# A change to a kernel

A Trainium2 kernel in raw Bass. Each change is traced through the code before it is run; then its result is given, and at the end why.

## The inputs

From the reference program:

~~~python
D_MODEL = 1024
BATCH = 1
SEQ = 256
DEPTH = 1
DEC_BATCH = 8
DEC_SEQ = 4
PAST_LEN = 2048
PAGE_SIZE = 128
A_HEADS = 8
A_HEAD_DIM = 64
A_WIDTH = A_HEADS * A_HEAD_DIM
DILATED = ((128, 1), (512, 4), (2048, 16))
WIN_MAX = max(w for w, _ in DILATED)
QB = 128
POOL_WINDOWS = (2, 4, 8, 16)
POOL_GROUPS = len(POOL_WINDOWS)
B_WIDTH = D_MODEL - A_WIDTH
POOL_GROUP_DIM = B_WIDTH // POOL_GROUPS
POOL_STATE = max(POOL_WINDOWS) - 1
MIX_IN = 3 * A_WIDTH + B_WIDTH
MIX_OUT = A_WIDTH + B_WIDTH
N_MEM = 256
X_HEADS = 4
X_HEAD_DIM = D_MODEL // X_HEADS
X_WIDTH = X_HEADS * X_HEAD_DIM
N_EXPERTS = 32
TOP_K = 4
D_FF = D_MODEL
SWIGLU_LIMIT = 7.0
SWIGLU_ALPHA = 1.702
MOE_BLOCK = 128
N_BUCKETS = 32
REL_MAX_DIST = WIN_MAX
RMS_EPS = 1e-6
NEG = -1e30
kernel_name = 'hybrid_dilated_pool_moe_decode_step'
_drawn_inputs = setup_inputs
def setup_inputs(seed: int = 0) -> dict:
    key = jax.random.key(seed)
    ks = iter(jax.random.split(key, 32))
    def nrm(shape, scale=1.0):
        return jax.random.normal(next(ks), shape, jnp.float32) * scale
    def gain(shape):
        return 1.0 + nrm(shape, 0.05)
    lb = min(WIN_MAX, PAST_LEN)
    return {
        'x_prompt': nrm((BATCH, SEQ, D_MODEL)),
        'x_sample': nrm((DEC_BATCH, DEC_SEQ, D_MODEL)),
        'cache_k_win': nrm((DEPTH, DEC_BATCH, lb, A_HEADS, A_HEAD_DIM)),
        'cache_v_win': nrm((DEPTH, DEC_BATCH, lb, A_HEADS, A_HEAD_DIM)),
        'state_pool': nrm((DEPTH, DEC_BATCH, POOL_STATE, B_WIDTH)),
        'cache_mem_k': nrm((DEPTH, DEC_BATCH, N_MEM, X_HEADS, X_HEAD_DIM)),
        'cache_mem_v': nrm((DEPTH, DEC_BATCH, N_MEM, X_HEADS, X_HEAD_DIM)),
        'mem_prompt': nrm((BATCH, N_MEM, D_MODEL)),
        'rel_bias': nrm((N_BUCKETS, A_HEADS), 0.5),
        'g_mix': gain((DEPTH, D_MODEL)),
        'w_in': nrm((DEPTH, D_MODEL, MIX_IN), D_MODEL ** -0.5),
        'w_pool': nrm((DEPTH, POOL_GROUPS, POOL_GROUP_DIM, POOL_GROUP_DIM), POOL_GROUP_DIM ** -0.5),
        'pool_scale': gain((DEPTH, B_WIDTH)),
        'w_out': nrm((DEPTH, MIX_OUT, D_MODEL), MIX_OUT ** -0.5),
        'g_mem': gain((DEPTH, D_MODEL)),
        'g_x': gain((DEPTH, D_MODEL)),
        'w_xq': nrm((DEPTH, D_MODEL, X_WIDTH), D_MODEL ** -0.5),
        'w_xk': nrm((DEPTH, D_MODEL, X_WIDTH), D_MODEL ** -0.5),
        'w_xv': nrm((DEPTH, D_MODEL, X_WIDTH), D_MODEL ** -0.5),
        'w_xo': nrm((DEPTH, X_WIDTH, D_MODEL), X_WIDTH ** -0.5),
        'g_ff': gain((DEPTH, D_MODEL)),
        'w_router': nrm((DEPTH, D_MODEL, N_EXPERTS), D_MODEL ** -0.5),
        'b_router': nrm((DEPTH, N_EXPERTS), 0.01),
        'w_gate_up': nrm((DEPTH, N_EXPERTS, D_MODEL, 2 * D_FF), D_MODEL ** -0.5),
        'b_gate_up': nrm((DEPTH, N_EXPERTS, 2 * D_FF), 0.01),
        'w_down': nrm((DEPTH, N_EXPERTS, D_FF, D_MODEL), D_FF ** -0.5),
        'b_down': nrm((DEPTH, N_EXPERTS, D_MODEL), 0.01),
        'g_final': gain((D_MODEL,)),
    }
def setup_inputs(seed=0):
    import zlib
    import numpy as np
    out = dict(_drawn_inputs(seed))
    spreads = {}
    factors = {'g_x': 3.142, 'b_gate_up': 8.0, 'b_down': 8.0}
    for name, (base, spread) in spreads.items():
        noise = np.random.default_rng([zlib.crc32(name.encode()), seed]).standard_normal(out[name].shape)
        drawn = base * np.exp(spread * noise) if base else spread * noise
        out[name] = __import__('jax').numpy.asarray(drawn.astype(out[name].dtype))
    for name, factor in factors.items():
        out[name] = (out[name] * factor).astype(out[name].dtype)
    return out
~~~

## The kernel

This version passes the check below. Parts that the changes do not touch are left out, as marked.

~~~python
import math
from contextlib import ExitStack
import concourse.bass as bass
import numpy as np
from concourse import mybir
P = 128
D = 1024
KC = D // P
SEQ, DEC_B, DEC_T = 256, 8, 4
NS = DEC_B * DEC_T
T = SEQ + NS
TOK = [(0, P), (P, P), (SEQ, NS)]
PAST = 2048
HEADS, HD = 8, 64
AW = HEADS * HD
# ... lines 16 to 41 left out
def constants():
# ... lines 43 to 51 left out
    window += [bias_rows(128 + t - r, np.where(r >= t, 0.0, NEG)) for t in range(DEC_T)]
    key_t = np.arange(NS) % DEC_T
    fresh = [bias_rows(t - key_t, 0.0) for t in range(DEC_T)]
    kb, kt = np.arange(NS)[:, None] // DEC_T, np.arange(NS)[:, None] % DEC_T
    qb, qt = np.arange(NS)[None, :] // DEC_T, np.arange(NS)[None, :] % DEC_T
    fresh_mask = np.where((kb == qb) & (kt <= qt), np.where(kt == qt, math.log(3.0), 0.0), NEG)
    first = np.array([[1.0 / min(i + 1, w) for i in range(16)] for w in POOLW])
    n = np.arange(NTAB)
    col = np.arange(AW)
    own = ((p[:, None] // 32 == p[:, None] // 8 % 4) & (p[:, None] % 8 == col[None, :] // HD)).astype(np.float32)
    diag = np.concatenate([own, (p[:, None] // 32 == np.arange(DEC_T)[None, :]).astype(np.float32)], 1)
# ... lines 63 to 79 left out
def build(nc, i, o):
    f32, bf16, u32, i32 = mybir.dt.float32, mybir.dt.bfloat16, mybir.dt.uint32, mybir.dt.int32
    ALU, ACT, AX = mybir.AluOpType, mybir.ActivationFunctionType, mybir.AxisListType
    ds = bass.ds
    ctx = ExitStack()
    with ctx:
        def sb(name, shape, dt=f32):
            return ctx.enter_context(nc.sbuf_tensor(name, shape, dt))
        def sem(name):
            return ctx.enter_context(nc.semaphore(name))
        toep_dram = nc.dram_tensor("toep_dram", (HEADS, TOEP), f32, kind="Internal").ap()
# ... lines 91 to 98 left out
        att = sb("att", [P, 10112])
# ... lines 100 to 112 left out
        kwin = [wf[:, 4608 * s:4608 * s + 4608].rearrange("p (s n) -> p s n", n=AW) for s in range(2)]
        kfirst = slimf[:, 3584:8192].rearrange("p (s n) -> p s n", n=AW)
        vwin = wf[:, 9216:13824].rearrange("p (s n) -> p s n", n=AW)
        prod = wf[:, 13824:15360].rearrange("p (s n) -> p s n", n=AW)
        prod_first = slimf[:, 512:2048].rearrange("p (s n) -> p s n", n=AW)
        pool_rows = slimf[0:NS, 2048:3072]
        cmem = [wf[:, 2048 * s:2048 * s + 2048].rearrange("p (m n) -> p m n", n=D) for s in range(8)]
        qn = att[:, 0:1536].rearrange("p (t n) -> p t n", n=AW)
        kn = att[:, 1536:3072].rearrange("p (t n) -> p t n", n=AW)
        vn = att[:, 3072:4608].rearrange("p (t n) -> p t n", n=AW)
        qkvn = att[:, 0:4608].rearrange("p (c t n) -> p c t n", c=3, n=AW)
        qT = att[:, 4608:5760].rearrange("p (c n) -> p c n", n=T)
        kT = att[:, 5760:6912].rearrange("p (c n) -> p c n", n=T)
        UP = STATE + SEQ
        uP = att[:, 6912:6912 + 4 * UP].rearrange("p (g n) -> p g n", n=UP)
        bias = att[:, 8000:10048].rearrange("p (h n) -> p h n", n=SEQ)
        mvf = mv[:, :, :].rearrange("p t n -> p (t n)")
        dT = mvf[:, 0:1152].rearrange("p (g n) -> p g n", n=T)
        US = STATE + DEC_T
# ... lines 132 to 137 left out
        before = mkTf[:, 256:384]
# ... lines 139 to 144 left out
        toep_sb = att[0:HEADS, 8000:8000 + TOEP]
        anti = hn[:, 2, 788:788 + P]
        S_ = [small[:, 128 * s:128 * s + 96].rearrange("p (k t h) -> p k t h", k=3, t=DEC_T) for s in range(2)]
        bs = att[:, 10048:10048 + 64]
        bsw = sb("bsw", [P, 3, DEC_T, HEADS])
        bfr = sb("bfr", [NS, DEC_B, DEC_T, HEADS])
        pp = sb("pp", [P, 4, DEC_T, HEADS])
        pr = sb("pr", [P, 4, DEC_T, HEADS])
        fmask = sb("fmask", [NS, NS])
        cfirst = bs.rearrange("p (g n) -> p g n", n=16)
        pscale = sb("pscale", [P, 4])
        mx = small[:, 256:288]
        gm = small[:, 288:320]
        zs = small[:, 320:352]
        zz = small[:, 352:384]
# ... lines 160 to 165 stand in the diff
        ktm = [att[:, 2048 * s:2048 * s + 2048].rearrange("p (k n) -> p k n", n=NMEM) for s in range(2)]
        QB = DEC_B * (NS + DEC_T)
        qm = att[:, 4608:4608 + KC * QB]
        xown = hn[:, 0:2, :].rearrange("p t n -> p (t n)")[:, 0:D + 16]
        px = att[:, 4096:4352]
        pxT = att[:, 4608:5120].rearrange("p (m b n) -> p m b n", m=2, n=32)
        xkept = [wf[:, 12288 + 1024 * s:13312 + 1024 * s] for s in range(2)]
        logit = att[:, 4096:4192].rearrange("p (t n) -> p t n", n=EXPERTS)
        top = att[:, 4192:4216].rearrange("p (t n) -> p t n", n=8)
        idxf = att[:, 4216:4240].rearrange("p (t n) -> p t n", n=8)
        gate = sb("gate", [P, 3, TOPK])
        hot = att[:, 4240:4624].rearrange("p (t k n) -> p t k n", k=TOPK, n=EXPERTS)
        msk = att[:, 4624:4720].rearrange("p (t n) -> p t n", n=EXPERTS)
        gmat = att[:, 4720:4816].rearrange("p (t n) -> p t n", n=EXPERTS)
        posn = att[:, 4816:4912].rearrange("p (t n) -> p t n", n=EXPERTS)
        prodr = att[:, 4912:5296].rearrange("p (t k n) -> p t k n", k=TOPK, n=EXPERTS)
        gT = att[0:EXPERTS, 5336:5336 + T]
        brow = att[0:1, 5632:5664]
        cntf = att[0:1, 5664:5665]
        table = att[:, 5760:5760 + 3 * NTAB].rearrange("p (t n) -> p t n", n=NTAB)
        expert1 = att[0:96, 6260:6260 + NTAB]
        parts = att[0:96, 6912:7936].bitcast(bf16)
        braw = att[0:96, 8000:10048]
        bdn = scr[0:EXPERTS, 0:D]
        onehot = att[:, 0:192].bitcast(bf16).rearrange("p (t n) -> p t n", n=2 * CAP)
        xe = [att[:, 8000 + 1024 * s:9024 + 1024 * s].rearrange("p (k n) -> p k n", n=2 * CAP) for s in range(2)]
        gc, uc, gu, sg = (att[:, 512 * s:512 * s + 512] for s in (1, 2, 3, 4))
        aT = att[:, 2560:3072].rearrange("p (j h n) -> p j h n", j=4, h=2)
        act_ = uc
        pick = att[0:96, 3776:3808].bitcast(bf16)
        gated = att[:, 3808:4192].rearrange("p (t n) -> p t n", n=2 * CAP)
        back = [att[:, 4240:4240 + T], att[:, 4912:4912 + T]]
# ... lines 198 to 206 left out
        TURN = 7
        bank = [ctx.enter_context(nc.psum_tensor(f"bank{b}", [P, 512], f32)) for b in range(8)]
        sx_bank = bank[7]
        jobs = []
        def add(*name):
            jobs.append(name)
# ... lines 213 to 225 left out
        for t in range(DEC_T):
            add("qb", 0, t)
# ... lines 228 to 240 left out
        add("qb", 1, 0), add("qb", 1, 1)
# ... lines 242 to 244 left out
        for b in range(1, DEC_B):
            add("qb", b, 2), add("pt", b - 1)
# ... lines 247 to 250 left out
            add("qb", b, 3), add("o", b - 1), add("s", b, 0), add("s", b, 1)
            if b + 1 < DEC_B:
                add("qb", b + 1, 0), add("qb", b + 1, 1)
# ... lines 254 to 287 left out
        add("pos", 1), add("count")
        number = {name: n for n, name in enumerate(jobs)}
        assert len(number) == len(jobs)
        bank_full = [sem(f"bank_full{b}") for b in range(TURN)]
        bank_free = [sem(f"bank_free{b}") for b in range(TURN)]
        def place(name):
            n = number[name]
            return n % TURN, n // TURN
        def take(pe, *name):
            b, use = place(name)
            if use:
                pe.wait_ge(bank_free[b], use)
            return bank[b], bank_full[b]
        def product(eng, *name):
            b, use = place(name)
            eng.wait_ge(bank_full[b], use + 1)
            return bank[b], bank_free[b]
        def read_out(eng, *name):
            b, use = place(name)
            eng.wait_ge(bank_free[b], use + 1)
        loaded = {}
        def load(eng, name, out, in_):
            eng.dma_start(out, in_).then_inc(loaded[name], 16)
# ... lines 311 to 323 left out
        late_k, late_v = sem("late_k"), sem("late_v")
# ... lines 325 to 340 left out
        zpart = sem("zpart")
        zall = sem("zall")
        prob = sem("prob")
        xs_part = sem("xs_part")
        xs_full = sem("xs_full")
        qm_in = sem("qm_in")
        xmax_in = sem("xmax_in")
        xexp = sem("xexp")
        xprob = sem("xprob")
# ... lines 350 to 355 stand in the diff
        gmats = sem("gmats")
        most_in = sem("most_in")
        stored = {n: sem(f"stored_{n}") for n in ("copies", "kv", "pool", "mk", "mv", "y")}
        dve_done = sem("dve_done")
        act_done = sem("act_done")
        pool_done = sem("pool_done")
        onehot_in, pick_in, xe_in, xg_full, gc_in, uc_in, gu_in, sg_in, a_in, at_full, at_in, y_read = (
            sem(n) for n in ("onehot_in", "pick_in", "xe_in", "xg_full", "gc_in", "uc_in", "gu_in", "sg_in", "a_in", "at_full",
# ... lines 364 to 375 left out
        KEEP = PAST - DEC_T
        pieces = []
        for b in range(DEC_B):
            for src, dst in (("cache_k_win", "k_win_sample"), ("cache_v_win", "v_win_sample")):
                for h in range(2):
                    pieces.append(tuple(ap.rearrange("s h d -> (s h d)").rearrange("(c j a n) -> c a j n", c=2, a=16, j=8)[h]
                                        for ap in (o[dst][0, b, 0:KEEP], i[src][0, b, DEC_T:PAST])))
# ... lines 383 to 390 left out
        def _(sp):
# ... lines 392 to 406 left out
            def copy(n):
                for _ in range(n):
# ... lines 409 to 426 left out
            window(kfirst, i["cache_k_win"], 0, k_in[0])
# ... lines 428 to 434 left out
            skew = bass.AP(toep_dram.tensor, 0, [[1, P], [TOEP, HEADS], [1, SEQ]])
# ... lines 436 to 438 left out
            window(kwin[1], i["cache_k_win"], 1, k_in[1])
# ... lines 440 to 445 left out
            for b in range(1, DEC_B):
                if b + 1 < DEC_B:
                    sp.wait_ge(scored, b)
                    window(kwin[(b + 1) % 2], i["cache_k_win"], b + 1, k_in[(b + 1) % 2])
# ... lines 450 to 536 left out
        def _(pool):
            step = [0]
            def link(ins):
                step[0] += 1
                ins.then_inc(pool_done, 1)
                pool.wait_ge(pool_done, step[0])
            nc.gpsimd.memset(ones[:, :], 1.0).then_inc(consts, 1)
            nc.gpsimd.memset(kfirst[:, 4:8, :], 0.0).then_inc(cleared, 1)
            pool.dma_start(o["pool_sample"][0, :, 0:STATE - DEC_T, :], i["state_pool"][0, :, DEC_T:STATE, :]).then_inc(stored["pool"], 16)
            gff_rows = i["g_all"][:, 3, :].rearrange("(b k) a -> a b k", k=KC)
            for a in range(KC):
                pool.dma_start(gff[16 * a:16 * a + 16, :], gff_rows[a], allow_slow_non_contiguous=True).then_inc(gff_in, 16)
            read_out(pool, "toep")
            pool.dma_start(toep_dram[:, :], toep_sb).then_inc(toep_out, 16)
            read_out(pool, "utp")
# ... lines 552 to 558 stand in the diff
                    for c, (kp, ks) in ((1, ("k_win_prompt", "k_win_sample")), (2, ("v_win_prompt", "v_win_sample"))):
                        read_out(pool, "qkv", 0, c), read_out(pool, "qkv", 1, c), read_out(pool, "qkv", 2)
# ... lines 561 to 568 stand in the diff
                            for h in range(2):
# ... lines 570 to 575 stand in the diff
            pool.dma_start(o["mem_v_prompt"][0, 0].rearrange("(p t) h d -> p t (h d)", p=P), mv[:, :, :]).then_inc(stored["mv"], 16)
            for s in range(3):
                pool.wait_ge(loaded[f"braw{s}"], 16)
            link(nc.gpsimd.tensor_copy(parts, braw))
            for s in (1, 2):
                link(nc.gpsimd.tensor_tensor(braw[32 * s:32 * s + 32, :], braw[32 * s:32 * s + 32, :],
                                             parts[32 * s:32 * s + 32, :], ALU.subtract))
            for s in (1, 2):
# ... lines 584 to 621 left out
        def _(act):
            A = nc.scalar.activation
            step = [0]
            def link(ins):
                step[0] += 1
                ins.then_inc(act_done, 1)
                act.wait_ge(act_done, step[0])
# ... lines 629 to 635 left out
            def rows_out(t):
                for c in range(3):
                    ps, s = product(act, "qkv", t, c)
                    A(qkvn[:, c, t, :], ps[:, :], ACT.Copy, scale=HD ** -0.5 if c == 0 else 1.0).then_inc(s, 1)
            for c in range(4):
                ps, s = product(act, "u", c)
                A(uP[:, c, STATE:UP], ps[:, 0:SEQ], ACT.Copy)
                link(A(unew[:, c, :], ps[:, SEQ:T], ACT.Copy))
                A(uS[:, c, :, STATE:US], ps[:, SEQ:T].rearrange("p (b t) -> p b t", t=DEC_T), ACT.Copy).then_inc(s, 1)
            rows_out(0)
            ps, s = product(act, "toep")
            A(toep_sb, ps[0:HEADS, 0:TOEP], ACT.Copy).then_inc(s, 1)
            ps, s = product(act, "state")
            A(uS[:, :, :, 0:STATE], ps[:, 0:480].rearrange("p (g b n) -> p g b n", g=4, n=STATE), ACT.Copy).then_inc(s, 1)
            def late_rows(win, done):
                for s in range(4):
                    ins = A(win[32 * s:32 * s + 32, 8, :], win[96:128, s, :], ACT.Copy)
                ins.then_inc(done, 1)
            def late_keys(b):
                act.wait_ge(k_in[b % 2], 64 * (b // 2 + 1))
                late_rows(kwin[b % 2] if b else kfirst, late_k)
# ... lines 657 to 662 stand in the diff
                    ps, s = product(act, name, t)
                    A(dst[:, :, t0:t0 + n], ps[:, :].rearrange("p (c n) -> p c n", n=P)[:, :, 0:n], ACT.Copy).then_inc(s, 1)
            late_keys(0)
            ps, s = product(act, "qkv", 2)
            for c in range(3):
                ins = A(qrows[NS * c:NS * c + NS, :], ps[0:NS, :], ACT.Copy, scale=HD ** -0.5)
            ins.then_inc(qrows_in, 1)
            for c in range(3):
                ins = A(qkvn[0:NS, c, 2, :], ps[NS * c:NS * c + NS, :], ACT.Copy, scale=HD ** -0.5 if c == 0 else 1.0)
            ins.then_inc(s, 1)
            ps, s = product(act, "utp")
            A(pool_rows[0:STATE, 0:512], ps[0:STATE, :], ACT.Copy).then_inc(s, 1)
            ps, s = product(act, "uts")
            A(pool_rows[:, 512:1024], ps[0:NS, :], ACT.Copy).then_inc(s, 1)
            turned_in(2), turned_in(0)
            act.wait_ge(loaded["pscale"], 16)
            for g in range(4):
                ps, s = product(act, "pool", g)
                A(tb[:, 4 + g, :], ps[:, 0:T], ACT.Copy, scale=pscale[:, g:g + 1]).then_inc(s, 1)
# ... lines 682 to 687 stand in the diff
                nk = P * (UNITS[u][1] + 1)
                act.wait_ge(summed, 2 * u + 2)
                for h in range(2):
                    A(lg[u % 2][:, h, 0:nk], lg[u % 2][:, h, 0:nk], ACT.Exp, bias=stat[:, 8 + 4 * (u % 2) + h:9 + 4 * (u % 2) + h],
                      accum_out=stat[:, 10 + 4 * (u % 2) + h:11 + 4 * (u % 2) + h]).then_inc(expd, 1)
            def unit_pt(u):
                w = 2 * P * (UNITS[u][1] + 1)
                ps, s = product(act, "pt", u)
                A(pT[u % 2].rearrange("p c n -> p (c n)")[:, 0:w], ps[:, 0:w], ACT.Copy).then_inc(s, 1)
            def unit_out(u):
                hp, qt = UNITS[u]
                ps, s = product(act, "o", u)
                A(tb[:, hp, P * qt:P * qt + P], ps[:, 0:P], ACT.Copy).then_inc(s, 1)
            def fill(name):
                kind, t, h = name
                ps, s = product(act, *name)
                if kind == "trm":
                    for c in range(4):
                        ins = A(ta[:, 4 * h + c, P * t:P * t + P], ps[:, P * c:P * c + P], ACT.Copy,
                                scale=gcol[:, 1, 4 * h + c:4 * h + c + 1])
                    ins.then_inc(s, 1)
                elif kind == "mk":
                    A(hn[:, t, 512 * h:512 * h + 512], ps[:, :], ACT.Copy).then_inc(s, 1)
                elif kind == "trmk":
                    A(mkT[:, 4 * h:4 * h + 4, P * t:P * t + P], ps[:, :].rearrange("p (c n) -> p c n", n=P), ACT.Copy).then_inc(s, 1)
                else:
                    A(mv[:, t, 512 * h:512 * h + 512], ps[:, :], ACT.Copy).then_inc(s, 1)
            def sample_exp(b):
                act.wait_ge(shifted, b + 1)
                A(pr[:, :, :, :], pp[:, :, :, :], ACT.Exp).then_inc(sexp, 1)
            def sample_out(b):
                ps, s = product(act, "pvt", b)
                c0 = SEQ + DEC_T * b
# ... lines 721 to 730 stand in the diff
                sample_exp(b - 1)
# ... lines 732 to 741 stand in the diff
            sample_out(DEC_B - 2)
            unit_out(DEC_B - 1)
            late_values(DEC_B - 1)
            sample_exp(DEC_B - 1)
            act.wait_ge(stored["mk"], 16)
            act.wait_ge(stored["pool"], 48)
            for t, (t0, n) in enumerate(TOK):
                if t == 1:
                    sample_out(DEC_B - 1)
                for part in ([("out", t, 0), ("out", t, 1)] if t < 2 else [("out", 2)]):
                    read_out(act, *part)
                root(5 + t, n, x[0:n, t, :], hn[0:n, t, :])
            def keys_in(b):
                for m in range(2):
                    ps, s = product(act, "trck", b, m, 0)
                    A(ktm[b % 2][:, 0:4, P * m:P * m + P], ps[:, :].rearrange("p (c n) -> p c n", n=P), ACT.Copy).then_inc(s, 1)
            act.wait_ge(stored["kv"], 64)
            keys_in(0), keys_in(1)
            for c in range(8):
                ps, s = product(act, "xq", c)
                A(tb[:, c, :], ps[:, 0:T], ACT.Copy, scale=XHD ** -0.5).then_inc(s, 1)
            def prompt_exp(u):
                act.wait_ge(summed, 17 + u)
                ps, _ = product(act, "xs", u)
                A(lg[u % 2][:, 0, :], ps[:, 0:256], ACT.Exp, bias=stat[:, 8 + 4 * (u % 2):9 + 4 * (u % 2)],
                  accum_out=stat[:, 10 + 4 * (u % 2):11 + 4 * (u % 2)]).then_inc(expd, 1)
                b_, _ = place(("xs", u))
                A(lg[u % 2][:, 1, :], ps[:, 256:512], ACT.Exp, bias=stat[:, 9 + 4 * (u % 2):10 + 4 * (u % 2)],
                  accum_out=stat[:, 11 + 4 * (u % 2):12 + 4 * (u % 2)]).then_inc(bank_free[b_], 1)
            def prompt_pt(u):
                ps, s = product(act, "xpt", u)
                A(pT[u % 2].rearrange("p c n -> p (c n)"), ps[:, :], ACT.Copy).then_inc(s, 1)
            def prompt_out(u):
                hp, qt = XUNITS[u]
                ps, s = product(act, "xo_", u)
                A(ta[:, 4 * hp:4 * hp + 4, P * qt:P * qt + P], ps[:, :].rearrange("p (c n) -> p c n", n=P), ACT.Copy).then_inc(s, 1)
# ... lines 778 to 790 left out
            ps, s = product(act, "xpts")
            for m in range(2):
                ins = A(pxT[:, m, :, 0:16].rearrange("p b (h t) -> p b h t", t=DEC_T),
                        ps[:, P * m:P * m + P].rearrange("p (h b t) -> p b h t", b=DEC_B, t=DEC_T), ACT.Copy)
# ... lines 795 to 797 left out
            for g in range(2):
                ps, s = product(act, "pvxt", g)
                A(ta[:, :, SEQ + 16 * g:SEQ + 16 * g + 16], ps[:, 0:128].rearrange("p (c n) -> p c n", n=16), ACT.Copy).then_inc(s, 1)
            for t in ROUTED:
                n = TOK[t][1]
                for part in ([("xo", t, 0), ("xo", t, 1)] if t < 2 else [("xo", 2)]):
                    read_out(act, *part)
                root(16 + t, n, x[0:n, t, :], hn[0:n, t, :])
                if t == 2:
                    act.wait_ge(normed, 10)
                    for c in (1, 2):
                        ins = A(hn[NS * c:NS * c + NS, 2, :], hn[0:NS, 2, :], ACT.Copy)
# ... lines 810 to 814 left out
            A(gT, bank_b[0:EXPERTS, 0:T], ACT.Copy).then_inc(gt_in, 1)
# ... lines 816 to 818 left out
            def step_(n, i, pair):
                act.wait_ge(gc_in, n + 1)
                A(sg, gc, ACT.Sigmoid, scale=1.702).then_inc(sg_in, 1)
                if i % 2:
                    act.wait_ge(back_full, pair + 1)
                    A(back[i // 2], bank_b[:, 0:T], ACT.Copy).then_inc(back_in, 1)
                act.wait_ge(at_full, n + 1)
                A(aT.rearrange("p j h n -> p (j h n)"), bank_t[:, :], ACT.Copy).then_inc(at_in, 1)
                act.wait_ge(slim_used, 8 * n + 16)
                for h in range(2):
                    ins = A(ye[i // 2][CAP * (i % 2):CAP * (i % 2) + CAP, 512 * h:512 * h + 512], bank_y[CAP * h:CAP * h + CAP, :], ACT.Copy)
# ... lines 830 to 844 left out
        def _(dve):
            V = nc.vector
            step = [0]
            def link(ins):
                step[0] += 1
                ins.then_inc(dve_done, 1)
                dve.wait_ge(dve_done, step[0])
            def inverse_root(col, n, count):
                dve.wait_ge(squares, count)
                r, v, w = stat[0:n, col:col + 1], meansq[0:n, col:col + 1], meansq[0:n, 40:41]
                V.tensor_scalar(v, v, 1.0 / D, EPS, ALU.mult, ALU.add)
                link(V.reciprocal(r, r))
                link(V.tensor_tensor(w, r, r, ALU.mult))
                link(V.tensor_tensor(w, w, v, ALU.mult))
                link(V.tensor_scalar(w, w, -0.5, 1.5, ALU.mult, ALU.add))
                link(V.tensor_tensor(r, r, w, ALU.mult))
            def norm(col, n, src, dst, count):
                inverse_root(col, n, count)
                V.tensor_scalar(dst, src, stat[0:n, col:col + 1], None, ALU.mult).then_inc(normed, 1)
            def norm_turned(t, n, count):
                norm(16 + t, n, x[0:n, t, :].rearrange("n (p k) -> n k p", k=KC), hn[0:n, t, :].rearrange("n (k p) -> n k p", p=P), count)
            def gained(name, dst, col, tiles=(0, 1, 2)):
                for t in tiles:
                    t0, n = TOK[t]
                    for h in range(2):
                        ps, s = product(dve, name, t, h)
                        V.tensor_tensor(dst[:, 4 * h:4 * h + 4, t0:t0 + n], ps[:, :].rearrange("p (c n) -> p c n", n=P)[:, :, 0:n],
                                        col[:, 4 * h:4 * h + 4].unsqueeze(2).broadcast_to([P, 4, n]), ALU.mult).then_inc(s, 1)
# ... lines 873 to 880 left out
            ps, s = product(dve, "bias_w")
            V.tensor_copy(bsw[:, :, :, :].rearrange("p k t h -> p (k t h)"), ps[:, 0:96]).then_inc(s, 1)
            ps, s = product(dve, "bias_f")
            dve.wait_ge(loaded["cfresh"], 16)
            for b in range(DEC_B):
                ins = V.tensor_tensor(bfr[:, b, :, :], ps[0:NS, 0:32].rearrange("p (t h) -> p t h", h=HEADS),
                                      fmask[:, 4 * b:4 * b + 4].unsqueeze(2).broadcast_to([NS, DEC_T, HEADS]), ALU.add)
            ins.then_inc(s, 1)
            dve.wait_ge(loaded["cfirst"], 16)
            for c in range(4):
                read_out(dve, "u", c)
            read_out(dve, "state")
            for g, w in enumerate(POOLW):
# ... lines 894 to 901 left out
                V.scalar_tensor_tensor(out=dT[:, g, 0:SEQ], in0=sp_[:, STATE:UP], scalar=1.0 / w, in1=uP[:, g, STATE:UP],
                                       op0=ALU.mult, op1=ALU.subtract)
                V.scalar_tensor_tensor(out=dT[:, g, SEQ:T].rearrange("p (b t) -> p b t", t=DEC_T), in0=ss_[:, :, STATE:US], scalar=1.0 / w,
                                       in1=uS[:, g, :, STATE:US], op0=ALU.mult, op1=ALU.subtract)
                link(V.tensor_tensor(stat[:, 40:56], sp_[:, STATE:STATE + 16], cfirst[:, g, :], ALU.mult))
# ... lines 907 to 918 left out
            def logits(u):
# ... lines 920 to 924 left out
                for h in range(2):
                    ps, s = product(dve, "s", u, h)
                    V.tensor_tensor(lg[u % 2][:, h, 0:nk], ps[:, 0:nk], bias[:, 2 * hp + h, SEQ - nk:SEQ], ALU.add).then_inc(s, 1)
                for h in range(2):
                    read_out(dve, "s", u, h)
                    c = 8 + 4 * (u % 2) + h
                    V.tensor_reduce(stat[:, c:c + 1], lg[u % 2][:, h, 0:nk], AX.X, ALU.max, negate=True).then_inc(summed, 1)
            def share(u, n, nk):
                c = 10 + 4 * (u % 2)
                link(V.reciprocal(stat[:, c:c + 2], stat[:, c:c + 2]))
                V.tensor_tensor(lg[u % 2][:, :, 0:nk], lg[u % 2][:, :, 0:nk],
                                stat[:, c:c + 2].unsqueeze(2).broadcast_to([P, 2, nk]), ALU.mult).then_inc(scaled, 1)
            def shift(b):
                dve.wait_ge(gmax, b + 1)
                s = S_[b % 2]
                V.tensor_tensor(pp[:, 0:3, :, :].rearrange("p k t h -> p k (t h)"), s.rearrange("p k t h -> p k (t h)"),
                                gm.unsqueeze(1).broadcast_to([P, 3, 32]), ALU.subtract)
# ... lines 942 to 944 left out
            def sums(b):
                dve.wait_ge(sexp, b + 1)
                V.tensor_reduce(zs, pr[:, :, :, :].rearrange("p k t h -> p (t h) k"), AX.X, ALU.add).then_inc(zpart, 1)
            def shares(b):
                dve.wait_ge(zall, b + 1)
                link(V.reciprocal(zz, zz))
                V.tensor_tensor(pr[:, :, :, :].rearrange("p k t h -> p k (t h)"), pr[:, :, :, :].rearrange("p k t h -> p k (t h)"),
                                zz.unsqueeze(1).broadcast_to([P, 4, 32]), ALU.mult).then_inc(prob, 1)
            def keep(b):
                if b:
                    b_, use = place(("pvt", b - 1))
                    dve.wait_ge(bank_full[b_], use + 1)
                else:
                    dve.wait_ge(loaded["diag"], 16)
                ps, s = product(dve, "pv", b)
# ... lines 960 to 974 stand in the diff
                ps, s = product(dve, "fresh", h)
# ... lines 976 to 982 stand in the diff
                read_out(dve, "fresh", h)
            largest_score(0)
            for t in range(2):
                norm(3 + t, P, hn[:, t, :], hn[:, t, :], 4 + t)
            dve.wait_ge(loaded["toep"], 16)
            for g in range(4):
                b_, use = place(("pool", g))
                dve.wait_ge(bank_full[b_], use + 1)
            logits(0)
            for b in range(1, DEC_B):
# ... lines 993 to 999 stand in the diff
                        (shift, sums, shares)[t](b - 1)
                    if b >= 2 and t == 0:
                        keep(b - 2)
                    if t == 2:
                        logits(b)
                largest_score(b)
            dve.wait_ge(expd, 2 * DEC_B)
            share(DEC_B - 1, DEC_B, P * (UNITS[DEC_B - 1][1] + 1))
# ... lines 1008 to 1012 left out
            def residual(name, t, halves=(0, 1)):
                if t < 2:
                    n = P
                    for h in halves:
                        ps, s = product(dve, name, t, h)
# ... lines 1018 to 1020 left out
                ps, s = product(dve, name, 2)
                for part in range(2):
                    for h in range(2):
                        dst = x[0:NS, 2, 512 * h:512 * h + 512]
                        g = NS * (2 * part + h)
                        ins = V.tensor_tensor(dst, dst, ps[g:g + NS, :], ALU.add)
                    if part == 0:
# ... lines 1028 to 1035 left out
            def keys_in(b):
                for m in range(2):
                    ps, s = product(dve, "trck", b, m, 1)
# ... lines 1039 to 1041 left out
            for c in range(8):
                read_out(dve, "xq", c)
                V.tensor_copy(qm[:, QB * c:QB * c + QB].rearrange("p (b n) -> p b n", b=DEC_B)[:, :, 0:DEC_T],
                              tb[:, c, SEQ:T].rearrange("p (b t) -> p b t", t=DEC_T)).then_inc(qm_in, 1)
            def xmax(u):
# ... lines 1047 to 1049 left out
                ps, _ = product(dve, "xs", u)
                c = 8 + 4 * (u % 2)
                V.tensor_reduce(stat[:, c:c + 2], ps[:, :].rearrange("p (h n) -> p h n", n=NMEM), AX.X, ALU.max, negate=True).then_inc(summed, 1)
            def xshare(u):
                read_out(dve, "xs", u)
# ... lines 1055 to 1065 left out
            V.tensor_reduce(stat[:, 40:41], sx_bank[:, 0:NMEM], AX.X, ALU.max, negate=True).then_inc(xmax_in, 1)
# ... lines 1067 to 1069 left out
            V.tensor_scalar(px, px, stat[:, 41:42], None, ALU.mult).then_inc(xprob, 1)
# ... lines 1071 to 1073 left out
            for g in range(2):
                for h in range(2):
                    ps, s = product(dve, "pvx", g, h)
                    V.tensor_tensor(xkept[g][:, 512 * h:512 * h + 512], ps[:, :], xown[:, 512 * h:512 * h + 512], ALU.mult).then_inc(s, 1)
            def largest(t):
                n = TOK[t][1]
                ps, s = product(dve, "route", t)
                V.tensor_copy(logit[0:n, t, :], ps[0:n, 0:EXPERTS]).then_inc(s, 1)
                read_out(dve, "route", t)
# ... lines 1083 to 1085 left out
                link(V.tensor_tensor(hot[0:n, t], iota[0:n, 0:EXPERTS].unsqueeze(1).broadcast_to([n, TOPK, EXPERTS]),
                                     idxf[0:n, t, 0:TOPK].unsqueeze(2).broadcast_to([n, TOPK, EXPERTS]), ALU.is_equal))
                V.tensor_reduce(msk[0:n, t, :], hot[0:n, t].rearrange("p k e -> p e k"), AX.X, ALU.add).then_inc(hots, 1)
            def slots(t):
                n = TOK[t][1]
                ps, s = product(dve, "pos", t)
                V.tensor_copy(posn[0:n, t, :], ps[0:n, 0:EXPERTS]).then_inc(s, 1)
                read_out(dve, "pos", t)
                link(V.scalar_tensor_tensor(out=table[0:n, t, 0:EXPERTS], in0=posn[0:n, t, :], scalar=FAR, in1=msk[0:n, t, :],
                                            op0=ALU.add, op1=ALU.mult))
# ... lines 1096 to 1120 left out
            ps, s = product(dve, "count")
            link(V.tensor_reduce(cntf, ps[0:1, 0:EXPERTS], AX.X, ALU.max))
# ... lines 1123 to 1125 left out
            def evac_xe(half, buf, bk=bank_x):
                V.tensor_tensor(xe[buf][:, 4 * half:4 * half + 4, :], bk[:, :].rearrange("p (k n) -> p k n", n=2 * CAP),
                                gff[:, 4 * half:4 * half + 4].unsqueeze(2).broadcast_to([P, 4, 2 * CAP]), ALU.mult).then_inc(xe_in, 1)
            dve.wait_ge(loaded["expert"], 16)
            V.tensor_scalar(pick, ones[0:96, 0:CAP], expert1[:, 0:1], None, ALU.mult).then_inc(pick_in, 1)
# ... lines 1131 to 1135 left out
            for t, (t0, n) in enumerate(TOK):
                link(V.tensor_scalar(stat[0:n, 20 + t:21 + t], top[0:n, t, 0:1], -1.0, None, ALU.mult))
# ... lines 1138 to 1144 left out
            for t, (t0, n) in enumerate(TOK):
                link(V.reciprocal(stat[0:n, 24 + t:25 + t], stat[0:n, 24 + t:25 + t]))
                link(V.tensor_scalar(gate[0:n, t, :], gate[0:n, t, :], stat[0:n, 24 + t:25 + t], None, ALU.mult))
                link(V.tensor_tensor(prodr[0:n, t], hot[0:n, t], gate[0:n, t, :].unsqueeze(2).broadcast_to([n, TOPK, EXPERTS]), ALU.mult))
                V.tensor_reduce(gmat[0:n, t, :], prodr[0:n, t].rearrange("p k e -> p e k"), AX.X, ALU.add).then_inc(gmats, 1)
            crowd = dve.value_load(most[0:1, 0:1], min_val=0, max_val=T)
            dve.sem_inc(z_read, 1)
            def add_back(pair, q, last=False):
                t, h = BACK[q]
                dve.wait_ge(z_read, 5 * (pair + 1) + q + 1)
                dve.wait_ge(z_full, 5 * (pair + 1) + q + 1)
# ... lines 1156 to 1164 left out
                if last and q in (1, 2, 4):
                    dve.wait_ge(z_read, 5 * (pair + 1) + q + 2)
                    dve.sem_inc(xsum, 1)
            def step_(n, e, i, pair):
                if i % 2:
                    for t, (t0, m) in enumerate(TOK):
                        for a in range(2):
                            ins = V.tensor_scalar(gated[0:m, t, CAP * a:CAP * a + CAP], iota[0:m, 0:CAP], table[0:m, t, ds(n + a - 1, 1)],
                                                  gmat[0:m, t, ds(e + a - 1, 1)], ALU.is_equal, ALU.mult)
                    ins.then_inc(gated_in, 1)
                else:
                    add_back(pair - 1, 0)
# ... lines 1177 to 1181 left out
                V.scalar_tensor_tensor(out=gu, in0=uc, scalar=1.0, in1=gc, op0=ALU.add, op1=ALU.mult).then_inc(gu_in, 1)
                dve.wait_ge(gu_in, n + 1)
                dve.wait_ge(sg_in, n + 1)
                V.tensor_tensor(act_.rearrange("p (j i) -> p i j", j=4), gu.rearrange("p (i j) -> p i j", j=4),
                                sg.rearrange("p (i j) -> p i j", j=4), ALU.mult).then_inc(a_in, 1)
                V.tensor_scalar(pick, ones[0:96, 0:CAP], expert1[:, ds(n + 1, 1)], None, ALU.mult).then_inc(pick_in, 1)
# ... lines 1188 to 1191 left out
                for q in ((1, 2), (3, 4))[i % 2]:
                    add_back(pair - 1, q)
# ... lines 1194 to 1196 left out
            with dve.If(crowd > CAP):
# ... lines 1198 to 1201 left out
                for q in range(5):
                    add_back(STEPS // 2 - 1, q, last=True)
            with dve.Else():
                for q in range(5):
                    add_back(EXPERTS // 2 - 1, q, last=True)
            dve.wait_ge(loaded["gfin"], 16)
            for c, t in enumerate(LAST):
                n = TOK[t][1]
                inverse_root(32 + t, n, 12 + c)
                V.scalar_tensor_tensor(out=xout[t][0:n, :], in0=x[0:n, t, :], scalar=stat[0:n, 32 + t:33 + t], in1=gfin[0:n, :],
                                       op0=ALU.mult, op1=ALU.mult).then_inc(fin, 1)
        @block.tensor
        def _(pe):
# ... lines 1215 to 1227 left out
            for t in range(3):
                read_out(pe, "tr1", t, 0), read_out(pe, "tr1", t, 1)
# ... lines 1230 to 1246 left out
            for kind in range(3):
                for t in range(DEC_T):
# ... lines 1249 to 1252 left out
            for t in range(DEC_T):
# ... lines 1254 to 1257 left out
            M(ps[0:HEADS, 0:TOEP], rb, cb[:, 0:TOEP], start=True, stop=True).then_inc(s, 1)
# ... lines 1259 to 1269 left out
            for c in range(4):
                read_out(pe, "u", c)
# ... lines 1272 to 1279 left out
            def turn_rows(t):
                t0, n = TOK[t]
                for ci, name, src in ((0, "trq", qn), (1, "trk", kn)):
                    read_out(pe, *(("qkv", t, ci) if t < 2 else ("qkv", 2)))
# ... lines 1284 to 1291 left out
            read_out(pe, "trq", 2), read_out(pe, "trk", 2)
# ... lines 1293 to 1304 left out
            def row(b, t):
                ps, s = take(pe, "qb", b, t)
                r = DEC_T * b + t
                M(ps[:, :], rowsel[:, r:r + 1].broadcast_to([96, P]), qparts, start=True, stop=True).then_inc(s, 1)
# ... lines 1309 to 1328 left out
            for t in range(2):
                read_out(pe, "trq", t), read_out(pe, "trk", t)
# ... lines 1331 to 1340 left out
            def unit_values(u):
                hp, qt = UNITS[u]
                read_out(pe, "pt", u)
# ... lines 1344 to 1349 left out
            def rows_times(name, t, left, n, t0, halves=2):
                if t == 2:
                    ps, s = take(pe, name, 2)
                    for k in range(KC // 2):
                        for part in range(2):
                            kk = k + KC // 2 * part
                            for h in range(2):
                                g = NS * (2 * part + h)
# ... lines 1358 to 1375 left out
            def fill(name):
# ... lines 1377 to 1383 left out
                elif kind in ("mk", "mv"):
                    if h == 0:
                        read_out(pe, "trm", t, 0), read_out(pe, "trm", t, 1)
# ... lines 1387 to 1392 left out
                else:
                    read_out(pe, "mk", t, h)
# ... lines 1395 to 1398 left out
            def values(b):
# ... lines 1400 to 1404 left out
                for k, kind in enumerate((2, 0, 1, 3)):
                    for t in range(DEC_T):
# ... lines 1407 to 1412 left out
            def turn_values(b):
                read_out(pe, "pv", b)
                ps, s = take(pe, "pvt", b)
                for c in range(4):
                    ins = M(ps[:, 4 * c:4 * c + 4], kept[:, P * c:P * c + P], own[:, AW:AW + DEC_T], start=True, stop=True)
# ... lines 1418 to 1441 left out
            read_out(pe, "o", DEC_B - 1)
# ... lines 1443 to 1446 left out
            read_out(pe, "pvt", DEC_B - 1)
# ... lines 1448 to 1458 left out
            for t in range(3):
                read_out(pe, "tr2", t, 0), read_out(pe, "tr2", t, 1)
# ... lines 1461 to 1467 left out
            def cross_scores(b):
                for m in range(2):
                    read_out(pe, "trck", b, m, 0), read_out(pe, "trck", b, m, 1)
# ... lines 1471 to 1492 left out
            def xvalues(u):
                hp, qt = XUNITS[u]
                read_out(pe, "xpt", u)
# ... lines 1496 to 1523 left out
            read_out(pe, "xpts")
# ... lines 1525 to 1536 left out
            for g in range(2):
                read_out(pe, "pvx", g, 0), read_out(pe, "pvx", g, 1)
# ... lines 1539 to 1545 left out
            read_out(pe, "pvxt", 1)
            round_[0] = 5
            for u in range(4):
                read_out(pe, "xo_", u)
            def route(t):
                t0, n = TOK[t]
                read_out(pe, "tr3", t, 0), read_out(pe, "tr3", t, 1)
# ... lines 1553 to 1609 left out
            for name in jobs[-TURN:]:
                read_out(pe, *name)
# ... lines 1612 to 1615 left out
            def give_back(pair, q, buf, first=False):
# ... lines 1617 to 1621 left out
                elif q == 0:
                    pe.wait_ge(back_in, pair + 1)
                    pe.wait_ge(y_read, 2 * pair + 3)
                if q != 1:
                    pe.wait_ge(z_read, 5 * (pair + 1) + max(q, 1))
# ... lines 1627 to 1633 left out
            def step_(n, i, pair, first=False):
# ... lines 1635 to 1642 left out
                for k in range(KC):
# ... lines 1644 to 1655 left out
                    if k == 3 and i % 2 == 0:
                        give_back(pair - 1, 0, buf, first)
                if i % 2:
                    pe.wait_ge(gated_in, pair + 1)
# ... lines 1660 to 1665 left out
                give_back(pair - 1, 3 if i % 2 else 1, buf, first)
# ... lines 1667 to 1670 left out
                give_back(pair - 1, 4 if i % 2 else 2, buf, first)
# ... lines 1672 to 1696 left out
_OUTS = [
    ("y_prompt", (1, SEQ, D)), ("y_sample", (DEC_B, DEC_T, D)),
    ("k_win_prompt", (1, 1, SEQ, HEADS, HD)), ("v_win_prompt", (1, 1, SEQ, HEADS, HD)),
    ("pool_prompt", (1, 1, STATE, AW)),
    ("mem_k_prompt", (1, 1, NMEM, XH, XHD)), ("mem_v_prompt", (1, 1, NMEM, XH, XHD)),
    ("k_win_sample", (1, DEC_B, PAST, HEADS, HD)), ("v_win_sample", (1, DEC_B, PAST, HEADS, HD)),
    ("pool_sample", (1, DEC_B, STATE, AW)),
# ... lines 1704 to 1707 left out
def kernel(**inputs):
# ... lines 1709 to 1717 left out
    arrays["g_final_rows"] = _np.ascontiguousarray(_np.broadcast_to(_np.asarray(inputs["g_final"]), (P, D)))
# ... lines 1719 to 1723 left out
    return tuple(r.results[0][f"out_{n}"] for n, _ in _OUTS)
~~~

## The check

Each version is built for the chip and then run in the instruction-level simulator with its race detector on. The run must end, and the outputs must be finite and agree with the reference within bounds. A version can fail by a data race, a semaphore race, a deadlock, NaN or inf, wrong values, a read of memory that it has not written, or a refusal by the build. The simulator fills memory that was never written with NaN and refuses most reads of bytes that still belong to an earlier tile.

## Change 1, to the kernel above

~~~diff
--- before.py
+++ after.py
@@ -160,6 +160,8 @@
         stat = small[:, 384:440]
         own = hn[:, 2, 0:AW + DEC_T]
         kept = wf[:, 15360:15872]
+        qsb = att[:, 6912:7936].rearrange("p (s n) -> p s n", n=AW)
+        part = att[:, 0:512].rearrange("p (t h n) -> p t h n", t=DEC_T, h=HEADS)
         qrows = slimf[0:96, 0:512]
         qparts = hn[0:96, 2, 516:772].bitcast(bf16)
         rowsel = hn[0:96, 2, 772:788].bitcast(bf16)
@@ -350,6 +352,11 @@
         parts_in = sem("parts_in")
         qrows_in = sem("qrows_in")
         qparts_in = sem("qparts_in")
+        row_used = sem("row_used")
+        late_prod = sem("late_prod")
+        late_summed = sem("late_summed")
+        late_half = sem("late_half")
+        late_scored = sem("late_scored")
         toph = sem("toph")
         hots = sem("hots")
         gexp = sem("gexp")
@@ -552,7 +559,27 @@
             pool.dma_start(o["pool_prompt"][0, 0], pool_rows[0:STATE, 0:512]).then_inc(stored["pool"], 16)
             read_out(pool, "uts")
             pool.dma_start(o["pool_sample"][0, :, STATE - DEC_T:STATE, :], pool_rows[:, 512:1024]).then_inc(stored["pool"], 16)
+            def late_row(b, t):
+                n = DEC_T * b + t
+                kw, pd = (kwin[b % 2], prod) if b else (kfirst, prod_first)
+                read_out(pool, "qb", b, t)
+                if n:
+                    pool.wait_ge(late_scored, n)
+                nc.gpsimd.tensor_tensor(pd[:, 2, :], kw[:, 8, :], qsb[:, t % 2, :], ALU.mult).then_inc(late_prod, 1)
+                pool.wait_ge(late_prod, n + 1)
+                full = pd[:, 2, :].rearrange("p (h d) -> p h d", d=HD)
+                nc.gpsimd.tensor_tensor(full[:, :, 0:32], full[:, :, 0:32], full[:, :, 32:64], ALU.add).then_inc(late_half, 1)
+                pool.wait_ge(late_half, n + 1)
+                nc.gpsimd.tensor_tensor(part[:, t, :, :], full[:, :, 0:16], full[:, :, 16:32], ALU.add).then_inc(late_scored, 1)
+            def sum_all(b):
+                pool.wait_ge(zpart, b + 1)
+                nc.gpsimd.partition_all_reduce(zz, zs, P, bass.bass_isa.ReduceOp.add).then_inc(zall, 1)
             for b in range(DEC_B):
+                pool.wait_ge(late_k, b + 1)
+                late_row(b, 0), late_row(b, 1)
+                if b:
+                    sum_all(b - 1)
+                late_row(b, 2), late_row(b, 3)
                 pool.wait_ge(scored, b + 1)
                 nc.gpsimd.partition_all_reduce(gm, mx, P, bass.bass_isa.ReduceOp.max).then_inc(gmax, 1)
                 if b == 0:
@@ -561,8 +588,6 @@
                         pool.dma_start(o[kp][0, 0].rearrange("(t p) h d -> p t (h d)", p=P), qkvn[:, c, 0:2, :]).then_inc(stored["kv"], 16)
                         pool.dma_start(o[ks][0, :, KEEP:PAST].rearrange("b t h d -> b t (h d)"),
                                        qkvn[0:NS, c, 2, :]).then_inc(stored["kv"], 16)
-                pool.wait_ge(zpart, b + 1)
-                nc.gpsimd.partition_all_reduce(zz, zs, P, bass.bass_isa.ReduceOp.add).then_inc(zall, 1)
                 if b in (3, 4):
                     if b == 3:
                         for t in range(2):
@@ -570,6 +595,7 @@
                                 read_out(pool, "mk", t, h)
                         pool.dma_start(o["mem_k_prompt"][0, 0].rearrange("(p t) h d -> p t (h d)", p=P),
                                        hn[:, 0:2, :]).then_inc(stored["mk"], 16)
+            sum_all(DEC_B - 1)
             for t in range(2):
                 for h in range(2):
                     read_out(pool, "mv", t, h)
@@ -657,6 +683,13 @@
             def late_values(b):
                 act.wait_ge(v_in, 64 * (b + 1))
                 late_rows(vwin, late_v)
+            def row_copy(b, t):
+                n = DEC_T * b + t
+                if n >= 2:
+                    act.wait_ge(late_prod, n - 1)
+                    act.wait_ge(row_used, n - 1)
+                ps, s = product(act, "qb", b, t)
+                A(qsb[:, t % 2, :], ps[:, :], ACT.Copy).then_inc(s, 1)
             def turned_in(t):
                 t0, n = TOK[t]
                 for name, dst in (("trq", qT), ("trk", kT)):
@@ -682,6 +715,8 @@
             act.wait_ge(loaded["mem"], 16)
             for t in range(2):
                 root(3 + t, P, hn[:, t, :], mkTf[:, 0:D] if t == 0 else mkTf[:, D:2 * D])
+            for t in range(DEC_T):
+                row_copy(0, t)
             rows_out(1)
             turned_in(1)
             def unit_exp(u):
@@ -721,10 +756,12 @@
                 A(tb[:, 0:4, c0:c0 + DEC_T], ps[:, 0:16].rearrange("p (c t) -> p c t", t=DEC_T), ACT.Copy).then_inc(s, 1)
             unit_exp(0)
             late_keys(1)
+            row_copy(1, 0), row_copy(1, 1)
             for lot in range(2):
                 for f in FILL[0, lot]:
                     fill(f)
             for b in range(1, DEC_B):
+                row_copy(b, 2)
                 unit_pt(b - 1)
                 if b >= 2:
                     sample_out(b - 2)
@@ -732,10 +769,12 @@
                 late_values(b - 1)
                 for f in FILL[b, 0]:
                     fill(f)
+                row_copy(b, 3)
                 unit_out(b - 1)
                 unit_exp(b)
                 if b + 1 < DEC_B:
                     late_keys(b + 1)
+                    row_copy(b + 1, 0), row_copy(b + 1, 1)
                 for f in FILL[b, 1]:
                     fill(f)
             unit_pt(DEC_B - 1)
@@ -960,15 +999,19 @@
                 V.tensor_tensor(kept, ps[:, :], own[:, 0:AW], ALU.mult).then_inc(s, 1)
             def row(b, t):
                 kw, pd = (kwin[b % 2], prod) if b else (kfirst, prod_first)
-                ps, s = product(dve, "qb", b, t)
+                n = DEC_T * b + t
                 pair = kw[:, 0:8, :].rearrange("p (k s) n -> p k s n", k=2)[:, :, t, :]
-                V.tensor_tensor(pd[:, 0:2, :], pair, ps[:, :].unsqueeze(1).broadcast_to([P, 2, AW]), ALU.mult)
-                V.tensor_tensor(pd[:, 2, :], kw[:, 8, :], ps[:, :], ALU.mult).then_inc(s, 1)
                 read_out(dve, "qb", b, t)
-                link(V.tensor_reduce(S_[b % 2][:, :, t, :], pd.rearrange("p k (h d) -> p k h d", d=HD), AX.X, ALU.add))
+                V.tensor_tensor(pd[:, 0:2, :], pair, qsb[:, t % 2, :].unsqueeze(1).broadcast_to([P, 2, AW]), ALU.mult).then_inc(row_used, 1)
+                dve.wait_ge(row_used, n + 1)
+                link(V.tensor_reduce(S_[b % 2][:, 0:2, t, :], pd[:, 0:2, :].rearrange("p k (h d) -> p k h d", d=HD), AX.X, ALU.add))
             def largest_score(b):
                 s = S_[b % 2]
-                link(V.tensor_tensor(s, s, bsw[:, :, :, :], ALU.add))
+                dve.wait_ge(late_scored, DEC_T * b + DEC_T)
+                V.tensor_reduce(s[:, 2, :, :], part[:, :, :, :], AX.X, ALU.add).then_inc(late_summed, 1)
+                link(V.tensor_tensor(s[:, 0:2], s[:, 0:2], bsw[:, 0:2, :, :], ALU.add))
+                dve.wait_ge(late_summed, b + 1)
+                link(V.tensor_tensor(s[:, 2], s[:, 2], bsw[:, 2, :, :], ALU.add))
                 link(V.tensor_reduce(mx, s.rearrange("p k t h -> p (t h) k"), AX.X, ALU.max))
                 V.tensor_tensor(mx[0:NS, :], mx[0:NS, :], bfr[:, b, :, :].rearrange("p t h -> p (t h)"), ALU.max).then_inc(scored, 1)
             for h in range(2):
@@ -976,7 +1019,6 @@
                 dst = bfr[:, :, :, :].rearrange("p b t (c h) -> p h c (b t)", h=2)[:, h]
                 V.tensor_tensor(dst, dst, ps[0:NS, 0:128].rearrange("p (c q) -> p c q", q=NS), ALU.add).then_inc(s, 1)
             dve.wait_ge(k_in[0], 64)
-            dve.wait_ge(late_k, 1)
             for t in range(DEC_T):
                 row(0, t)
             for h in range(2):
@@ -993,7 +1035,6 @@
                 dve.wait_ge(expd, 2 * b)
                 share(b - 1, b, P * (UNITS[b - 1][1] + 1))
                 dve.wait_ge(k_in[b % 2], 64 * (b // 2 + 1))
-                dve.wait_ge(late_k, b + 1)
                 for t in range(DEC_T):
                     row(b, t)
                     if t < 3:
~~~

### Trace

1. The hunks in order.
 - Buffers: `qsb` is att columns 6912:7936, two slots of 512; `part` is att columns 0:512 as [P,4,8,16].
 - Semaphores: `row_used`, `late_prod`, `late_summed`, `late_half`, `late_scored`.
 - Pool: `late_row` multiplies `kw[:, 8, :]` by `qsb` into `pd[:, 2, :]`, folds 64 to 32 to 16, and writes `part[:, t]`. `sum_all(b-1)` moves between rows 1 and 2 of sample b, and `sum_all(7)` goes after the loop.
 - ACT: `row_copy` copies the "qb" bank into `qsb[:, t % 2]`, called at seven printed places.
 - DVE: `row` handles k = 0, 1 only and reads `qsb`. `largest_score` sums `part` into `s[:, 2]`. Both `late_k` waits leave DVE.

2. Buffer `qsb` over `uP` (6912:7996). Can ACT overwrite live `uP`? The readers are the DVE pooling, which ends in `dT`, and the PE turn behind "utp". ACT reads "utp" and then `product(act, "pool", g)` for g = 0..3 before `row_copy(0, 0)`. A pool product needs `dT`, hence the DVE reads before it. The chain DVE, PE, ACT covers it. `bias` and `toep_sb` begin at 8000 and `qsb` ends at 7936. Later, `parts` covers 6912:7936; Pool writes it after `sum_all(7)`, whose zpart 8 follows DVE row (7,3), and after its own late_prod 32. Closed. The definitions of `lg` and `pT` are left out, so an overlap with them cannot be tested.

3. Buffer `part` over `qn`, tile 0 (0:512). Its reader is PE "trq" 0. `turned_in(0)` waits for that product on ACT, `row_copy(0, 0)` follows, and Pool starts with `read_out(pool, "qb", 0, 0)`. The K and V stores read c = 1, 2, from column 1536. `rows_out(1)` writes q at 512:1024. `ktm[0]` covers 0:2048, but ACT gets there after shifted 8, which follows the DVE sum of `part` for sample 7. Closed.

4. Slots of `qsb`. n = 4b + t, so t % 2 equals n % 2.
 - n = 0, 1: no wait, first writes.
 - n = 2: `late_prod` >= 1 and `row_used` >= 1, so both readers of row 0 are finished.
 - n = 17 (b = 4, t = 1): both >= 16, row 15 read.
 - n = 31: both >= 30, row 29 read.
 Readers wait `read_out("qb", b, t)`, which the ACT copy now increments, once per job as before. PE takes the bank again only at bank_free >= use, so increments to one bank semaphore by different engines stay ordered. No ambiguous wait.

5. Pool chain. The Trainium skill warns that consecutive Pool instructions are not a barrier between Q7 cores. Here `late_prod` n+1 stands before the first fold, `late_half` n+1 before the second, and `late_scored` n before the next product overwrites `pd[:, 2]`. The in-place fold has output equal to in0, with in1 disjoint. Shapes are [P,8,32] and [P,8,16]. All operands are SBUF, which matters because GpSimd cannot reach PSUM; the PSUM read moved to ACT, which may. Each count rises by one per row.

6. Key row 8. `late_row(b, 0)` follows `late_k` >= b+1. DVE no longer waits for it, but reads only `kw[:, 0:8]`, covered by `k_in`. Could SP reload the buffer while ACT's `late_rows` or Pool still reads it? SP waits `scored` >= b before window b+1, whose buffer was used by b-1 from b = 2 on (sample 0 uses `kfirst`). `scored` = b follows `dve.wait_ge(late_scored, 4b)`, and that follows Pool's product and its `late_k` wait. Closed. `prod_first` and `prod` first receive Pool writes after a "qb" copy; for b = 1 that is also after `rows_out(1)`. The weight traffic beneath them is left out.

7. DVE. The product increments `row_used`, waits n+1, and reduces `pd[:, 0:2]` into `S_[:, 0:2, t]`. The two halves of `pd` have one writer each. In `largest_score(b)` late_scored >= 4b+4, so all four `part` rows are written. The reduce over 16 gives [P,4,8] into `s[:, 2]`; `late_summed` b+1 is waited before the bias add, and both bias adds are linked before `mx`. Pool overwrites `part` for b+1 only after `scored` b+1. The total over 64 values is the same sum regrouped.

8. `zs`, `zz`. `sums(b-1)` runs after row (b,1) on DVE; Pool does rows (b,0), (b,1), then `sum_all(b-1)`; `shares(b-1)` follows row (b,2). DVE row (b,2) needs `row_copy(b, 2)`, which needs late_prod and row_used 4b+1 only. No cycle. Each rewrite of `zs` or `zz` follows the previous reader through `zall` or `zpart`.

9. Middle trip, b = 4.
 - ACT does `row_copy(4, 2)` (both counts >= 17) and `unit_pt(3)`, whose share DVE did at the trip's start.
 - `row_copy(4, 3)` needs 18, that is row (4,1).
 - `unit_exp(4)` needs `logits(4)`, which DVE reaches after row (4,2) and `shares(3)`.
 - `row_copy(5, 1)` needs 20: Pool row (4,3) and DVE row (4,3), neither depending on later ACT work.
 The printed job order (qb b 2, pt, ..., qb b 3, o, s, qb b+1 0 and 1) equals ACT's reading order. The last trip skips `late_keys(8)`.

10. Pool blocks at b = 3 on `read_out(pool, "mk", t, h)`, now before `sum_all(3)` and `late_row(4, 0)`. Can ACT still deliver mk? ACT passes `row_copy(4, 1)` on late_prod 16, done before that block, and reaches FILL[3, 1]. Then `row_copy(4, 2)` needs 17. Any mk fill in FILL[4, 0] or later would be a deadlock. The FILL table is left out. Four kinds of (t, h) items, if 16 in all over 16 lots, would put trm and mk in the first eight, ending at FILL[3, 1]; this is plausible but not shown.

11. First trip. ACT frees qb (0, t) only after reading pool 0..3, and before qkv 1. If the pool jobs stood after the four qb jobs, pool 3 would be at least seven jobs behind qb (0,0), on or beyond its bank, and PE and ACT would wait on each other. Those `add` lines are left out. All other printed calls of `row_copy` follow job order exactly, which speaks for pool before qb. At b = 0 Pool's qkv wait is met by `rows_out(1)`, which needs nothing from later Pool rows.

12. Weighing. Slots, counts, aliases and values close on printed lines. What remains is the chance of a deadlock in steps 10 and 11, and an unseen alias of `qsb`. The riskiest new access is ACT's rewrite of a `qsb` slot with two reading engines, closed by `act.wait_ge(late_prod, n - 1)` and `act.wait_ge(row_used, n - 1)`. The forecast is that it passes.

Verdict before the run: it passes the check (chance of passing: 75 in 100).

### Result

The version passed the check. It also gave the right result on a Trainium2 chip.

## Why change 1 passed

A near version failed with a data race:

~~~text
PsumBankConflict: PSUM bank conflict (core 0): Activation READ(bank5) and the earlier DVE READ(bank5) both use PSUM bank 5, partitions 0-31, and nothing orders them: the earlier instruction is DVE instruction #89 and engine Activation is only synchronized with DVE instructions through #88.
Prior Instruction I-1647 : DVE TensorTensor wait:S[bank_full5]>=5 out=[dt.float32@slim_set+512:[[8192, 128], [1, 1024]]] in=[dt.float32@slim_set+3584:[[8192, 128], [2048, 2], [1, 512]], dt.float32@bank5_set:[[512, 128], [0, 2], [1, 512]]] op=AluOpType.mult  update:S[bank_free5]++1
[cut]
~~~

From that version to this one:

~~~diff
--- before.py
+++ after.py
@@ -300,7 +300,4 @@
             if use:
                 pe.wait_ge(bank_free[b], use)
-                last = jobs[number[name] - TURN]
-                if last[0] == "qb":
-                    pe.wait_ge(row_copied, DEC_T * last[1] + last[2] + 1)
             return bank[b], bank_full[b]
         def product(eng, *name):
@@ -356,5 +353,5 @@
         qrows_in = sem("qrows_in")
         qparts_in = sem("qparts_in")
-        row_copied = sem("row_copied")
+        row_used = sem("row_used")
         late_prod = sem("late_prod")
         late_summed = sem("late_summed")
@@ -566,5 +563,7 @@
                 n = DEC_T * b + t
                 kw, pd = (kwin[b % 2], prod) if b else (kfirst, prod_first)
-                pool.wait_ge(row_copied, n + 1)
+                read_out(pool, "qb", b, t)
+                if n:
+                    pool.wait_ge(late_scored, n)
                 nc.gpsimd.tensor_tensor(pd[:, 2, :], kw[:, 8, :], qsb[:, t % 2, :], ALU.mult).then_inc(late_prod, 1)
                 pool.wait_ge(late_prod, n + 1)
@@ -689,6 +688,7 @@
                 if n >= 2:
                     act.wait_ge(late_prod, n - 1)
-                ps, _ = product(act, "qb", b, t)
-                A(qsb[:, t % 2, :], ps[:, :], ACT.Copy).then_inc(row_copied, 1)
+                    act.wait_ge(row_used, n - 1)
+                ps, s = product(act, "qb", b, t)
+                A(qsb[:, t % 2, :], ps[:, :], ACT.Copy).then_inc(s, 1)
             def turned_in(t):
                 t0, n = TOK[t]
@@ -1000,8 +1000,9 @@
             def row(b, t):
                 kw, pd = (kwin[b % 2], prod) if b else (kfirst, prod_first)
-                ps, s = product(dve, "qb", b, t)
+                n = DEC_T * b + t
                 pair = kw[:, 0:8, :].rearrange("p (k s) n -> p k s n", k=2)[:, :, t, :]
-                V.tensor_tensor(pd[:, 0:2, :], pair, ps[:, :].unsqueeze(1).broadcast_to([P, 2, AW]), ALU.mult).then_inc(s, 1)
                 read_out(dve, "qb", b, t)
+                V.tensor_tensor(pd[:, 0:2, :], pair, qsb[:, t % 2, :].unsqueeze(1).broadcast_to([P, 2, AW]), ALU.mult).then_inc(row_used, 1)
+                dve.wait_ge(row_used, n + 1)
                 link(V.tensor_reduce(S_[b % 2][:, 0:2, t, :], pd[:, 0:2, :].rearrange("p k (h d) -> p k h d", d=HD), AX.X, ALU.add))
             def largest_score(b):
~~~

The easiest place to break is the "qb" bank, whose row now feeds two engines. In this version only ACT reads it: `A(qsb[:, t % 2, :], ps[:, :], ACT.Copy).then_inc(s, 1)`. DVE first does `read_out(dve, "qb", b, t)` and then multiplies from `qsb`, which is SBUF, so no second PSUM reader exists.

In the near version DVE took `product(dve, "qb", b, t)` and ACT copied the same bank. For row (0, 0), the one in the message, both waited only for `bank_full`; from row 2 on ACT also waited `late_prod`, which is Pool's count. `row_copied` ordered the PE and Pool, not DVE against ACT. The message names the pair: DVE TensorTensor I-1647 reading bank5, and an Activation read of bank5 synchronized with DVE only through #88. The rule is in the message and in the Trainium skill's page "PSUM — Partial Sum Buffer": two engines on one bank and quadrant collide, reads against reads included.

Moving DVE to `qsb` gives each slot two readers, so ACT's rewrite waits `late_prod` and `row_used`, each at n - 1, which is row n - 2 finished in the same slot.

The trace in hindsight. The forecast was right. Step 4 decided it: the ACT copy alone frees each bank, and slot n % 2 is rewritten only at counts n - 1. It closes the bank by semaphore counts and never names the conflict of two PSUM readers, which the near run shows. Recounted: n = 2 needs 1, n = 17 needs 16, n = 31 needs 30, and `qsb` ends at 7936 below 8000. Steps 2, 6, 10 and 11 rested on left-out lines, and 10 guessed at the FILL table. The pass settles the possible deadlocks of 10 and 11 for the simulator, where no `qsb` alias raced either; the reported right result on the chip supports both.

To carry over. When a second engine starts to use a PSUM product, check that the two engines' reads of that bank are ordered, or that one engine alone reads it; if it copies into an SBUF slot, count every reader of the slot before the next copy.
